# A change to a kernel

A Trainium2 kernel in raw Bass. Each change is traced through the code before it is run; then its result is given, and at the end why.

## The inputs

From the reference program:

~~~python
D_MODEL = 2048
BATCH = 1
SEQ = 256
DEPTH = 2
PLE_DIM = 256
EPS = 1e-6
RW_HEAD_DIM = 64
RW_WIDTH = D_MODEL // 4
RW_HEADS = RW_WIDTH // RW_HEAD_DIM
RW_DECAY_RANK = 32
RW_AAA_RANK = 32
RW_GATE_RANK = 96
RW_LN_EPS = 64e-5
RW_COLS = 3 * RW_WIDTH + RW_DECAY_RANK + RW_AAA_RANK + RW_GATE_RANK
GD_HEAD_DIM = 128
GD_WIDTH = 3 * D_MODEL // 8
GD_HEADS = GD_WIDTH // GD_HEAD_DIM
GD_CONV = 5
GD_CHUNK = 64
GD_COLS = 4 * GD_WIDTH + 4 * GD_HEADS
ML_V_DIM = 128
ML_QK_DIM = 64
ML_WIDTH = D_MODEL - RW_WIDTH - GD_WIDTH
ML_HEADS = ML_WIDTH // ML_V_DIM
ML_CHUNK = 64
ML_GATE_CAP = 15.0
ML_COLS = 2 * ML_HEADS * ML_QK_DIM + 2 * ML_WIDTH + 4 * ML_HEADS
N_IN = RW_COLS + GD_COLS + ML_COLS
D_FF = 11 * D_MODEL // 4
FFN_CONV = 3
kernel_name = "hybrid_rwkv7_gdn_mlstm_encoder"
~~~

The reference program's inputs, by name, type and shape:

~~~text
x: float32 [1, 256, 2048]
p: float32 [2, 1, 256, 256]
norm_mix: float32 [2, 2048]
w_in: float32 [2, 2048, 7120]
rw_shift_mu: float32 [2, 2, 1696]
rw_w0: float32 [2, 2, 512]
rw_w2: float32 [2, 2, 32, 512]
rw_a0: float32 [2, 2, 512]
rw_a2: float32 [2, 2, 32, 512]
rw_g2: float32 [2, 96, 512]
rw_k_k: float32 [2, 512]
rw_k_a: float32 [2, 512]
rw_r_k: float32 [2, 8, 64]
rw_ln_g: float32 [2, 512]
rw_ln_b: float32 [2, 512]
gd_conv_w: float32 [2, 5, 2304]
gd_a_log: float32 [2, 2, 6]
gd_dt_bias: float32 [2, 2, 6]
gd_norm_g: float32 [2, 128]
ml_i_bias: float32 [2, 2, 6]
ml_f_bias: float32 [2, 2, 6]
ml_norm_g: float32 [2, 768]
w_out: float32 [2, 2048, 2048]
norm_ffn: float32 [2, 2048]
w_up: float32 [2, 2048, 11264]
ffn_conv_w: float32 [2, 3, 11264]
ffn_conv_b: float32 [2, 11264]
w_down: float32 [2, 5632, 2048]
norm_ple: float32 [2, 2048]
w_ple_gate: float32 [2, 2048, 2048]
w_ple_proj: float32 [2, 256, 2048]
norm_final: float32 [2048]
~~~

## The kernel

This version passes the check below. Parts that the changes do not touch are left out, as marked.

~~~python
from contextlib import ExitStack
import math
import concourse.bass as bass
from concourse import mybir
from concourse.bass import ds
F32 = mybir.dt.float32
F32R = mybir.dt.float32r
BF16 = mybir.dt.bfloat16
I16 = mybir.dt.int16
ALU = mybir.AluOpType
ACT = mybir.ActivationFunctionType
AX_X = mybir.AxisListType.X
P = 128
# ... lines 14 to 17 left out
def trunk(nc, x, p, norm_mix, w_in, rw_shift_mu, rw_w0, rw_w2, rw_a0, rw_a2, rw_g2, rw_k_k, rw_k_a,
# ... lines 19 to 21 left out
    DEPTH, D, N_IN = w_in.shape
    T = x.shape[1]
    NT = T // P
    KT = D // P
# ... lines 26 to 34 left out
    FF = w_down.shape[1]
    FT = FF // P
    PLE = p.shape[3]
    assert NT == 2 and GP == MP and rw_a2.shape[2] == RD and 2 * RD <= 64 and GH % 2 == 0 and MH % 2 == 0
    RING, KS = 4, 2
    KSLOTS = KT // KS
# ... lines 41 to 54 left out
        if block[0] == "lora":
            return 2 * RD + P
        return sum(block[3]) if block[3] else (GT_W // 2 if block[0] == "gdt" else MT_W // 4)
    NO = D // 512
    NU = FT // 4
    SL_IN = 0
    SL_OUT = SL_IN + KSLOTS * NB
    SL_UP = SL_OUT + KSLOTS * NO
    SL_DOWN = SL_UP + 2 * KSLOTS * NU
# ... lines 64 to 69 stand in the diff
    rows, NR = {}, 0
    for name, n in (("norm0", KT), ("norm1", KT), ("norm2", KT), ("mu", 6 * RC), ("w0", 2 * RC), ("a0", 2 * RC),
                    ("k_k", RC), ("k_a", RC), ("r_k", RC), ("conv", TAPS * 3 * GH), ("fconv", FTAPS * 2 * FT),
                    ("fbias", 2 * FT), ("mu_wa", 2), ("mu_g", 2)):
        rows[name] = NR
        NR += n
    PT = -(-NR // P)
    with ExitStack() as ctx:
        def mono(ap, k=None):
            return ap.rearrange("p a c -> p (a c)")
# ... lines 80 to 89 left out
        H = sb("H", [P, NT, D])
        ring = sb("ring", [P, RING, KS, 512])
        whi = sb("whi", [P, RING, KS, 512], F32R)
        wlo = sb("wlo", [P, RING, KS, 512], F32R)
        u_place = place
        uhi = sb("uhi", [P, KT, T], F32R)
        ulo = sb("ulo", [P, KT, T], F32R)
        UA = at("UA", [P, KT, T], u_place)
        swa = UA[:, :, :].rearrange("p (k c d) t -> p k d c t", k=2, d=2)
        sc1_place = u_place + 4 * KT * T
# ... lines 100 to 114 left out
        small = sb("small", [P, 16])
# ... lines 116 to 119 left out
        pin = mono(heads[:, PT:PT + NT * PLE // P, :]).rearrange("p (t c) -> p t c", t=NT)
# ... lines 121 to 130 left out
        g_bytes = 4 * FT * T
        ghi = at("ghi", [P, FT, T], arena, F32R)
        glo = at("glo", [P, FT, T], arena + g_bytes, F32R)
# ... lines 134 to 136 left out
        TN = [sb(f"TN{d}", [P, 4, P]) for d in range(2)]
        TT = [sb(f"TT{d}", [P, 4, P]) for d in range(2)]
        XS = [sb(f"XS{d}", [P, 4, P]) for d in range(2)]
# ... lines 140 to 145 left out
        YB = sb("YB", [P, NT, D])
        assert arena + 2 * g_bytes <= place - 8 * D + 4 * RW
        projw = YB[:, :, :].rearrange("p k n -> p (k n)").rearrange("p (k n) -> p k n", k=PLE // P)
# ... lines 149 to 159 left out
        w2sb = YB[0:2 * RD, 0, RW:3 * RW].rearrange("p (d c) -> p d c", d=2)
        g2sb = YB[0:RG, 1, RW:2 * RW]
        ew = [YB[:, 1, RW + 3 * T * d:RW + 3 * T * (d + 1)].rearrange("p (k t) -> p k t", k=3) for d in range(2)]
        ch = YB[:, 0, RW:RW + 6 * T].rearrange("p (k t) -> p k t", k=6)
# ... lines 164 to 169 left out
        msq = mono(KB[1][:, :, :]).rearrange("p (k c) -> p k c", c=P)
# ... lines 171 to 174 left out
        pT = XS[0][:, :, :].rearrange("p a c -> p (a c)").rearrange("p (k t) -> p k t", t=T)
        ps = [ctx.enter_context(nc.psum_tensor(f"ps{i}", [P, 512], F32)) for i in range(8)]
        NAMES = """consts masks h_in rows_in mixp_in pin_in proj_in nf_in row_free mixp_free w2_in mln_in
            landed0 landed1 landed2 landed3 hi_ready lo_ready slot_done par_turned par_ready h_ready h_chunk rms_ready rstd_ready u_ready0 u_ready1 ut_psum ut_hi ut_ready
# ... lines 179 to 189 left out
        S = {n: sem(n) for n in NAMES}
# ... lines 191 to 246 left out
        def _(sp):
            for t in range(NT):
                sp.dma_start(H[:, t, :], x[0, t * P:(t + 1) * P, :]).then_inc(S["h_in"], 16)
            with sp.Fori(0, DEPTH) as L:
                base = sp.snap(L * SL)
                def load(slot, src, w, n):
                    sp.wait_ge(S["lo_ready"], n + (slot + 1))
                    sp.dma_start(ring[:, slot % RING, :, 0:w], src).then_inc(S[f"landed{slot % RING}"], 16)
# ... lines 255 to 262 left out
                for i, b in enumerate(blocks):
                    if i == 1:
                        sp.wait_ge(S["ut_ready"], L * 24 + 8)
# ... lines 266 to 281 left out
                sp.wait_ge(S["ut_ready"], L * 24 + 16)
                sp.dma_start(pin, p[L, 0].rearrange("(t q) c -> q t c", q=P)).then_inc(S["pin_in"], 16)
# ... lines 284 to 287 left out
                for i in range(NO):
                    if i == 1:
                        sp.wait_ge(S["ut_ready"], L * 24 + 24)
# ... lines 291 to 293 left out
            sp.wait_ge(S["h_ready"], 3 * DEPTH + 1)
            sp.dma_start(Z[:, 0:D], norm_final.partition_broadcast(P)).then_inc(S["nf_in"], 16)
            for t in range(NT):
                sp.wait_ge(S["fin_out"], t + 1)
                sp.dma_start(out[0, t * P:(t + 1) * P, :], YB[:, t, :]).then_inc(S["out_done"], 16)
            sp.wait_ge(S["out_done"], 16 * NT)
        @block.gpsimd
        def _(pool):
# ... lines 302 to 336 left out
            with pool.Fori(0, DEPTH) as L:
# ... lines 338 to 351 left out
                with pool.Fori(0, NU) as i:
# ... lines 353 to 355 left out
                    pool.tensor_copy(ghi[:, ds(i * 4, 4), :], up_buf(0))
                    pool.drain()
                    pool.tensor_tensor(glo[:, ds(i * 4, 4), :], up_buf(0), ghi[:, ds(i * 4, 4), :].bitcast(F32),
                                       ALU.subtract).then_inc(S["up_done"], 1)
        @block.tensor
        def _(pe):
            pe.sem_inc(S["slot_done"], RING)
            pe.sem_inc(S["lo_ready"], RING)
# ... lines 364 to 368 left out
            def turn(o_, a):
                n = a.shape[0]
                return pe.transpose(o_, a, ident[0:n, 0:n])
            def slot_wait(base, slot):
                pe.wait_ge(S["lo_ready"], base + (RING + slot + 1))
            def product(o_, a, b, first, last):
                mm(o_, a[0], b[0], first, False)
                mm(o_, a[0], b[1], False, False)
                return mm(o_, a[1], b[0], False, last)
            def wparts(slot, kk, lo, n):
                return tuple(w[:, slot % RING, kk, lo:lo + n] for w in (whi, wlo))
            def turn_rows(src, psum_sem):
                for g in range(4):
                    for t in range(NT):
                        if psum_sem == "ut_psum" and g % 2 == 0:
                            pe.wait_ge(S[f"u_ready{t}"], uq + (g // 2 + 1))
                        for c in range(4):
                            last = turn(ps[2 * g + t][:, c * P:(c + 1) * P], src[:, t, (4 * g + c) * P:(4 * g + c + 1) * P])
                        last.then_inc(S[psum_sem], 1)
            def token_product(hi, lo, slot0, base, kt, bank_of, before=None, after=None, at_slot=None):
                for i in range(NO):
                    if before:
                        before(i)
                    for k in range(kt // KS):
                        slot = slot0 + kt // KS * i + k
                        if at_slot:
                            at_slot(i, k)
                        slot_wait(base, slot)
                        for t in range(NT):
                            for kk in range(KS):
                                c = KS * k + kk
                                last = product(ps[bank_of(i, t)][:, :], (hi[:, c, t * P:(t + 1) * P], lo[:, c, t * P:(t + 1) * P]),
                                               wparts(slot, kk, 0, 512), c == 0, c == kt - 1)
                        last.then_inc(S["slot_done"], 1)
                    if after:
                        after(i)
            def rw_prepare(c, n, stage):
                if stage == 0:
                    pe.wait_ge(S["rw_sq"], n + 1)
                    mm(ps[7][:, 0:T], headones[:], ch[:, 2, :], True, True).then_inc(S["rw_ssq"], 1)
                    for t in range(NT):
                        last = turn(ps[3][:, t * P:(t + 1) * P], ch[:, 0, t * P:(t + 1) * P])
# ... lines 411 to 416 left out
            def invert_start(m2, d):
                pe.wait_ge(S["inv_t1"], m2 + (d + 1))
                for j in range(4):
                    last = turn(ps[4 * d + 1][:, j * P:(j + 1) * P], TT[d][:, j, :])
                last.then_inc(S["inv_t1p"], 1)
            def invert(m2, nt, between=None):
# ... lines 423 to 425 left out
                for lv in range(LEV):
                    for d in range(2):
# ... lines 428 to 431 left out
                        for j in range(4):
                            last = mm(ps[4 * d][:, j * P:(j + 1) * P], nt(d, j), TN[d][:, j, :], True, True)
# ... lines 434 to 442 left out
                            last = mm(ps[4 * d + 2][:, j * P:(j + 1) * P], XS[d][:, j, :], TT[d][:, j, :], True, True)
                        last.then_inc(S["inv_t"], 1)
                    if between and lv in between:
                        between[lv]()
            with pe.Fori(0, DEPTH) as L:
                base = pe.snap(L * SL)
                pe.wait_ge(S["h_ready"], L * 3 + 1)
                pe.wait_ge(S["rows_in"], L * ROWS_TOTAL + ROWS_TOTAL)
                for j in range(PT):
# ... lines 452 to 458 stand in the diff
                    if i >= 2:
                        pe.wait_ge(S["blk_evac"], nb + (i - 1))
                    g = 4 * (i % 2)
                    for k in range(KSLOTS):
                        slot = SL_IN + KSLOTS * i + k
                        if i == 0 and k % 2 == 0:
                            pe.wait_ge(S["ut_ready"], L * 24 + max(4, k + 2))
                        slot_wait(base, slot)
                        for c in range(len(tiles or ())):
                            off = 2 * RD * c if kind == "lora" else P * c
                            for kk in range(KS):
                                u = KS * k + kk
                                last = product(ps[g + c][:, 0:T], wparts(slot, kk, off, P), (uhi[:, u, :], ulo[:, u, :]),
                                               u == 0, u == KT - 1)
                        for t in range(0 if tiles else NT):
                            w = width((kind, b, c0, tiles))
                            for kk in range(KS):
                                u = KS * k + kk
                                last = product(ps[g + t][:, 0:w], (uhi[:, u, t * P:(t + 1) * P], ulo[:, u, t * P:(t + 1) * P]),
                                               wparts(slot, kk, 0, w), u == 0, u == KT - 1)
                        last.then_inc(S["slot_done"], 1)
# ... lines 480 to 502 left out
                def rw_pair(c, more):
# ... lines 504 to 517 left out
                    for d in range(2):
# ... lines 519 to 523 left out
                        for j in range(2):
                            last = turn(ps[4 * d + 3][:, T + j * P:T + (j + 1) * P], KB[d][:, j, F * P:(F + 1) * P])
# ... lines 526 to 588 left out
                for j, rowt in enumerate((TN[0], TT[0])):
                    rr = mono(rowt[0:MH, :, :], 4)
# ... lines 591 to 596 left out
                def ml_pair(n, n2, stage):
                    if stage == 1:
                        pe.wait_ge(S["ml_in"], n + 1)
                        for d in range(2):
                            for h in range(2):
                                last = mm(ps[4 * d + 3][:, h * T:(h + 1) * T], small[mh, 8 + h:9 + h].to_broadcast([MH, P]),
# ... lines 603 to 626 left out
                with pe.Fori(0, GP) as i:
# ... lines 628 to 631 left out
                    for j in range(2):
                        last = mm(ps[j][:, :], ones[:], mono(KB[j][:, :, :], 2), True, True)
                    last.then_inc(S["gd_ssq"], 1)
                    for h in range(2):
                        for t in range(NT):
                            last = turn(ps[2][:, (2 * h + t) * P:(2 * h + t + 1) * P], chg[:, h, t * P:(t + 1) * P])
                    last.then_inc(S["gd_vt"], 1)
                    pe.wait_ge(S["gd_qk"], n + 1)
                    for h in range(2):
                        for t in range(NT):
                            last = turn(ps[3][:, (2 * h + t) * P:(2 * h + t + 1) * P], AR[h][:, t, 0, :])
# ... lines 643 to 663 left out
                    for d in range(2):
# ... lines 665 to 667 left out
                        for h in range(2):
                            last = mm(ps[4 * d][:, h * P:(h + 1) * P], TT[d][:, 2 * h + F, :], TN[d][:, 2 * h + F, :], True, True)
# ... lines 670 to 693 left out
                        last.then_inc(S["gd_us"], 1)
                    for d in range(2):
                        B = 1 - FIRST[d]
                        pe.wait_ge(S["gd_usc"], n2 + (d + 1))
                        for h in range(2):
                            j = 2 * h + B
                            last = mm(ps[4 * d + 3][:, j * P:(j + 1) * P], scores[d][:, 3, j, :], KBt[d][:, h, :], True, True)
                        last.then_inc(S["gd_y"], 1)
                pe.wait_ge(S["gd_done"], L * GP + GP)
# ... lines 703 to 709 stand in the diff
                    n = pe.snap(L * NU + i)
                    la = pe.snap(base + i * (2 * KSLOTS))
                    for g in range(2):
                        pe.wait_ge(S["up_vconv" if g else "up_gconv"], n + 1)
                        for k in range(KSLOTS):
                            slot = SL_UP + KSLOTS * g + k
                            slot_wait(la, slot)
                            for c in range(4):
                                for kk in range(KS):
                                    u = KS * k + kk
                                    last = product(ps[4 * g + c][:, 0:T], wparts(slot, kk, c * P, P),
# ... lines 721 to 751 stand in the diff
            def a(o_, i_, f, **kw):
                return act.activation(o_, i_, f, **kw)
            def squares(n, i, junk):
                act.drain()
                act.wait_ge(S["h_chunk"], n + (i + 1))
                for t in range(NT):
                    k = NO * t + i
                    if t:
                        act.drain()
                    a(junk, H[:, t, 512 * i:512 * i + 512], ACT.Square, accum_out=ssum[:, k:k + 1])
            def rms(q):
                for t in range(NT):
                    act.drain()
                    a(small[:, 12:12 + NO], ssum[:, NO * t:NO * (t + 1)], ACT.Copy, accum_out=small[:, t:t + 1])
                act.drain()
                return a(small[:, 2:2 + NT], small[:, 0:NT], ACT.Sqrt, scale=1.0 / D, bias=epsb[:, 0:1])\
                    .then_inc(S["rms_ready"], 1)
            def normalise(q):
                act.wait_ge(S["rstd_ready"], q)
                for h in range(2):
                    cols = slice(h * D // 2, (h + 1) * D // 2)
                    a(YB[:, 1, cols], H[:, 1, cols], ACT.Copy, scale=small[:, 5:6]).then_inc(S["u_ready1"], 1)
            def rsqrt(o_, i_, scale, bias):
                a(o_, i_, ACT.Ln, scale=scale, bias=bias)
                act.drain()
                return a(o_, o_, ACT.Exp, scale=-0.5)
            def rw_prepare(n, n2, stage):
                if stage == 0:
# ... lines 780 to 782 left out
                    a(mono(Vt[:, 2:4, :], 2), ps[3][:, 0:T], ACT.Copy).then_inc(S["rw_vtc"], 1)
                if stage in (1, 2):
                    d = stage - 1
                    act.wait_ge(S["rw_cs"], n2 + stage)
                    a(ew[d][:, 0, :], cs[d][:, :], ACT.Exp, scale=-KAPPA)
                    a(ew[d][:, 1, :], cs[d][:, :], ACT.Exp, scale=KAPPA)
                    a(ew[d][:, 2, :], ew[d][:, 2, :], ACT.Exp, scale=-KAPPA)
                    a(mid[d][:, 3:4], mid[d][:, 2:3], ACT.Exp, scale=-KAPPA).then_inc(S["rw_exp"], 1)
            def t1(m2, between=None):
                for d in range(2):
                    act.wait_ge(S["inv_t1p"], m2 + (d + 1))
                    a(mono(TN[d][:, :, :], 4), ps[4 * d + 1][:, :], ACT.Copy).then_inc(S["inv_tn1"], 1)
                ml = act.snap(m2 * LEV)
                for lv in range(LEV):
                    for d in range(2):
                        if lv < LEV - 1:
                            act.wait_ge(S["inv_t"], ml + (2 * lv + d + 1))
                            a(mono(TN[d][:, :, :], 4), ps[4 * d + 1][:, :], ACT.Copy).then_inc(S["inv_tn"], 1)
                    if lv == LEV - 1:
                        act.wait_ge(S["inv_t"], ml + (2 * lv + 2))
                    a(mono(TT[1][:, :, :], 4), ps[6][:, :], ACT.Copy).then_inc(S["inv_tt1"], 1)
                    if between:
                        between(lv)
            def split_hi(base, landed, first, end):
                for slot in range(first, min(end, SL)):
                    w = slot_width(slot)
# ... lines 809 to 816 stand in the diff
                        if row is None:
                            last = a(uhi[:, 4 * g:4 * g + 4, t * P:(t + 1) * P], bank, ACT.Copy)
                        for c in range(4 if row is not None else 0):
                            k = 4 * g + c
                            last = a(uhi[:, k, t * P:(t + 1) * P], bank[:, c, :], ACT.Copy, scale=par[:, row + k:row + k + 1])
                        last.then_inc(S[hi_sem], 1)
            for i in range(NO - 1):
                squares(0, i, mono(XS[1][:, :, :]))
            with act.Fori(0, DEPTH) as L:
                sl = act.snap(L * SL)
                la = act.snap(L * (16 * SL // RING))
                split_hi(sl, la, 0, AHEAD)
                squares(act.snap(L * (3 * NO)), NO - 1, mono(XS[1][:, :, :]))
                rms(L * 3 + 1)
                normalise(L * 3 + 1)
                NSC = sum(b[0] in ("rw", "lora", "gdq") for b in blocks)
                act.wait_ge(S["par_ready"], L + 1)
                turned_hi("ut_psum", "ut_hi", act.snap(L * 24), rows["norm0"])
                def activated(i):
# ... lines 836 to 839 left out
                    if kind == "lora":
                        a(zlora[0:RD, 0, :], zlora[0:RD, 0, :], ACT.Tanh)
                        a(zlora[0:RG, 1, :], zlora[0:RG, 1, :], ACT.Sigmoid).then_inc(S["lora_act"], 1)
# ... lines 843 to 848 left out
                    if kind == "mlt":
                        z = zmt[:, :, max(MW, MT_W // 4 * b):min(2 * MW, MT_W // 4 * (b + 1))]
                        a(z, z, ACT.Sigmoid).then_inc(S["ml_sig"], 1)
                for i, (kind, b, c0, tiles) in enumerate(blocks):
                    end = SL_IN + KSLOTS * (i + 1)
                    split_hi(sl, la, end - KSLOTS + AHEAD, end + AHEAD)
# ... lines 855 to 858 left out
                    act.wait_ge(S["slot_done"], sl + (RING + end))
                    for c, w in enumerate(tiles):
# ... lines 861 to 864 left out
                        else:
                            col = rows["conv"] + TAPS // 2 * 3 * GH + 3 * b + c
                            sc, dst = par[:, col:col + 1], zgd[:, 3 * b + c, :]
                        last = a(dst, ps[4 * (i % 2) + c][0:w, 0:T], ACT.Copy, scale=sc)
                    last.then_inc(S["blk_scaled"], 1)
                for j, nm in enumerate(("w0", "a0")):
                    for c in range(RC):
                        act.wait_ge(S["lora_psum"], L * 8 + (4 * j + c + 1))
                        for d in range(2):
                            col = rows[nm] + RC * d + c
                            last = a(swa[:, j, d, c, :], ps[4 * j + c][:, d * T:(d + 1) * T], ACT.Sigmoid,
# ... lines 876 to 882 left out
                def gate_factors(lv):
                    if lv == 1:
                        act.wait_ge(S["gd_sp"], L + 1)
                        a(gpar[:, 1, :], gpar[:, 1, :], ACT.Exp)
                        a(gx[:, 1, :, :], gx[:, 1, :, :], ACT.Exp, scale=-1.0)
# ... lines 888 to 890 left out
                        a(gy[:, 1, :, :], gy[:, 0, :, :], ACT.Tanh, scale=1.0 / ML_GATE_CAP).then_inc(S["ml_tanh"], 1)
                    if lv == 3:
                        act.wait_ge(S["ml_f"], L + 1)
                        fg = gy[:, 1, :, 2 * MH:4 * MH]
                        a(fg, fg, ACT.Exp, scale=-1.0)
# ... lines 896 to 920 left out
                a(mgates[:, 2, :, :], mgates[:, 1, :, :], ACT.Exp, scale=-1.0).then_inc(S["ml_expm"], 1)
                def ml_pair(n2, lv):
                    if lv == 2:
                        for d in range(2):
                            act.wait_ge(S["ml_arg"], n2 + (d + 1))
                            a(ml_flat(d), ml_flat(d), ACT.Exp, scale=-1.0).then_inc(S["ml_d"], 1)
                with act.Fori(0, GP) as i:
# ... lines 928 to 931 left out
                    for j in range(2):
                        a(mono(ewg[j], 2), ps[j][:, :], ACT.Ln, bias=epsb[:, 0:1])
                    act.drain()
                    for j in range(2):
                        last = a(ewg[j], ewg[j], ACT.Exp, scale=-0.5)
                    last.then_inc(S["gd_rn"], 1)
                    act.wait_ge(S["gd_vt"], n + 1)
                    a(mono(Vt, 4), ps[2][:, :], ACT.Copy).then_inc(S["gd_vtc"], 1)
                    act.wait_ge(S["gd_kt"], n + 1)
                    a(mono(OT, 4), ps[3][:, :], ACT.Copy).then_inc(S["gd_ktc"], 1)
# ... lines 942 to 945 left out
                    for src, dst, lo, done in (("gd_u", ufg, 0, "gd_uf"), ("gd_us", KBt, T, "gd_usc")):
# ... lines 947 to 949 left out
                        for d in range(2):
                            act.wait_ge(S[src], n2 + (d + 1))
                            a(mono(dst[d][:, :, :], 2), ps[4 * d][:, lo:lo + T], ACT.Copy).then_inc(S[done], 1)
                    act.wait_ge(S["gd_ss"], n + 1)
                    rsqrt(st[:, 2, :], st[:, 1, :], 1.0 / P, epsb[:, 0:1]).then_inc(S["gd_rstd"], 1)
                turned_hi("yt_psum", "yt_hi", act.snap(L * 8))
                for i in range(NO):
                    split_hi(sl, la, SL_OUT + KSLOTS * i + AHEAD, SL_OUT + KSLOTS * (i + 1) + AHEAD)
                    squares(act.snap(L * (3 * NO) + NO), i, mono(XS[1][:, :, :]))
                rms(L * 3 + 2)
                normalise(L * 3 + 2)
                turned_hi("ut_psum", "ut_hi", act.snap(L * 24 + 8), rows["norm1"])
                with act.Fori(0, NU) as i:
                    n = act.snap(L * NU + i)
                    sli = act.snap(L * SL + i * (2 * KSLOTS))
                    lai = act.snap(L * (16 * SL // RING) + i * (16 * 2 * KSLOTS // RING))
                    for g in range(2):
                        end = SL_UP + KSLOTS * (g + 1)
                        split_hi(sli, lai, end - KSLOTS + AHEAD, end + AHEAD)
                        if g == 0:
                            act.wait_ge(S["up_done"], n + 1)
                        act.wait_ge(S["slot_done"], sli + (RING + end))
                        for c in range(4):
                            tap = rows["fconv"] + FTAPS // 2 * 2 * FT + FT * g + c
                            bias = rows["fbias"] + FT * g + c
                            last = a(up_buf(g)[:, c, :], ps[4 * g + c][:, 0:T], ACT.Identity, scale=par[:, ds(i * 4 + tap, 1)],
                                     bias=par[:, ds(i * 4 + bias, 1)])
                        last.then_inc(S["up_vact" if g else "up_gact"], 1)
# ... lines 978 to 997 stand in the diff
        @block.vector
        def _(v):
            v.wait_ge(S["consts"], 1)
            v.wait_ge(S["h_in"], 16 * NT)
            v.sem_inc(S["h_ready"], 1)
            v.sem_inc(S["h_chunk"], NO)
            MUL, ADD, SUB, MAX, MIN = ALU.mult, ALU.add, ALU.subtract, ALU.max, ALU.min
            def norm(q):
                v.wait_ge(S["rms_ready"], q)
                v.reciprocal(small[:, 4:4 + NT], small[:, 2:2 + NT]).then_inc(S["rstd_ready"], 1)
                v.drain()
                for h in range(2):
                    cols = slice(h * D // 2, (h + 1) * D // 2)
                    v.tensor_scalar(YB[:, 0, cols], H[:, 0, cols], small[:, 4:5], None, MUL).then_inc(S["u_ready0"], 1)
            def split_lo(base, first, end):
                for slot in range(first, min(end, SL)):
                    w = slot_width(slot)
# ... lines 1015 to 1022 stand in the diff
                        if row is None:
                            last = v.tensor_tensor(ulo[:, 4 * g:4 * g + 4, t * P:(t + 1) * P], bank,
                                                   uhi[:, 4 * g:4 * g + 4, t * P:(t + 1) * P].bitcast(F32), SUB)
                        for c in range(4 if row is not None else 0):
                            k = 4 * g + c
                            last = v.scalar_tensor_tensor(ulo[:, k, t * P:(t + 1) * P], bank[:, c, :], par[:, row + k:row + k + 1],
                                                          uhi[:, k, t * P:(t + 1) * P].bitcast(F32), MUL, SUB)
                        last.then_inc(S[ready_sem], 1)
            def add_taps(groups):
                for k in range(len(groups[0][2])):
                    for psum, z, taps in groups:
                        off, w = taps[k]
                        lo, hi = max(0, -off), T - max(0, off)
                        last = v.scalar_tensor_tensor(z[:, lo:hi], psum[:, lo + off:hi + off], w, z[:, lo:hi], MUL, ADD)
# ... lines 1037 to 1051 stand in the diff
                v.tensor_tensor(TT[d][:, :, :], nt, bmid(lev[1 - d][:, 0, :], 4), MUL).then_inc(S["inv_t1"], 1)
            def invert(m2, between=None):
                ml = v.snap(m2 * LEV)
                for lv in range(LEV):
                    for d in range(2):
                        v.wait_ge(S["inv_x"], ml + (2 * lv + d + 1))
                        v.tensor_tensor(XS[d][:, :, :], third(ps[4 * d][:, :], 4), bmid(lev[d][:, lv + 1, :], 4), MUL)\
                            .then_inc(S["inv_xs"], 1)
                    v.wait_ge(S["inv_t"], ml + (2 * lv + 1))
                    v.tensor_copy(mono(TT[0][:, :, :], 4), ps[2][:, :]).then_inc(S["inv_tt0"], 1)
                    if between:
                        between(lv)
            def head_squares(fam, sq):
# ... lines 1065 to 1067 left out
                v.tensor_reduce(st[:, 1, :], sq, AX_X, ADD).then_inc(S[fam + "_ss"], 1)
            def head_out(i, n, fam, gain, gate, col):
# ... lines 1070 to 1076 left out
                for t in range(NT):
                    last = v.tensor_tensor(YB[:, t, ds(i * T + col, T)].rearrange("p (h c) -> p h c", h=2), o4[:, :, t, :],
                                           gate(t), MUL)
                last.then_inc(S[fam + "_done"], 1)
            with v.Fori(0, DEPTH) as L:
                sl = v.snap(L * SL)
                split_lo(sl, 0, AHEAD)
# ... lines 1084 to 1087 left out
                for dst, m0, m1, k in ((0, rows["mu"], rows["mu"] + 3 * RC, 3 * RC), (3 * RC, rows["mu_wa"], rows["mu_wa"] + 1, 1),
                                       (3 * RC + 1, rows["mu_g"], rows["mu_g"] + 1, 1)):
                    v.tensor_tensor(mu_mid[:, dst:dst + k], par[:, m0:m0 + k], par[:, m1:m1 + k], ADD)
                v.drain()
                v.tensor_scalar(mu_mid[:, :], mu_mid[:, :], -1.0, 1.0, MUL, ADD).then_inc(S["par_ready"], 1)
                norm(L * 3 + 1)
                turned_lo("ut_hi", "ut_ready", v.snap(L * 24), rows["norm0"])
                nsc = 0
                NSC = sum(b[0] in ("rw", "lora", "gdq") for b in blocks)
                for i, (kind, b, c0, tiles) in enumerate(blocks):
                    g = 4 * (i % 2)
                    end = SL_IN + KSLOTS * (i + 1)
                    split_lo(sl, end - KSLOTS + AHEAD, end + AHEAD)
                    if kind in ("rw", "lora", "gdq"):
                        nsc += 1
                        v.wait_ge(S["blk_scaled"], L * NSC + nsc)
                        groups = []
                        for c, w in enumerate(tiles):
                            if kind == "gdq":
                                z = zgd[:, 3 * b + c, :]
                                cols = [(k - TAPS // 2, rows["conv"] + k * 3 * GH + 3 * b + c) for k in range(TAPS) if k != TAPS // 2]
                            elif kind == "rw":
                                z = zrw[:, RC * b + c, :]
                                cols = [(-1, rows["mu"] + RC * b + c), (1, rows["mu1"] + RC * b + c)]
                            else:
                                z = zlora[0:w, c, :]
                                m = rows[("mu_wa", "mu_g")[c]]
                                cols = [(-1, m), (1, m + 1)]
                            groups.append((ps[g + c][0:w, :], z, [(o_, par[0:w, m:m + 1]) for o_, m in cols]))
                        last = add_taps(groups)
                    else:
                        v.wait_ge(S["slot_done"], sl + (RING + end))
# ... lines 1120 to 1134 left out
                def rw_prepare(c, n, stage):
                    r_, k_, v_ = zrw[:, c, :], zrw[:, c + RC, :], zrw[:, c + 2 * RC, :]
                    def pcol(name):
                        return par[:, ds(c + rows[name], 1)]
# ... lines 1139 to 1143 left out
                    if stage in (1, 2):
# ... lines 1145 to 1148 left out
                        for t in range(NT):
# ... lines 1150 to 1152 left out
                            v.tensor_tensor_scan(o_, i_, i_, 0.0, ADD, ALU.bypass)
# ... lines 1154 to 1162 left out
                        v.tensor_tensor(mid[d][:, 2:3], cs[d][:, e:e + 1], mid[d][:, 1 - F:2 - F], ADD)
# ... lines 1164 to 1227 left out
                def rw_pair(c, more):
# ... lines 1229 to 1242 left out
                    for d in range(2):
                        v.wait_ge(S["rw_pv"], n2 + (d + 1))
                        v.tensor_copy(rf[d][:, 0, :], ps[4 * d + 3][:, 0:P])
                        v.tensor_copy(mono(KBt[d][:, :, :], 2), ps[4 * d + 3][:, T:2 * T]).then_inc(S["rw_rf"], 1)
# ... lines 1247 to 1273 left out
                    v.tensor_reduce(st[:, 1, :], q4, AX_X, ADD).then_inc(S["rw_var"], 1)
# ... lines 1275 to 1284 left out
                    v.tensor_tensor(YB[:, :, ds(c * P, P)], tt, sgate[:, :, ds(c * P, P)], MUL).then_inc(S["rw_done"], 1)
# ... lines 1286 to 1313 left out
                v.tensor_tensor(m_r, F_r, M_r, ADD).then_inc(S["ml_rows"], 1)
# ... lines 1315 to 1317 left out
                def ml_pair(i, n, n2, stage):
                    if stage == 0:
# ... lines 1320 to 1324 left out
                        v.tensor_copy(small[0:MH, 8:10], ident[0:MH, ds(i * 2, 2)]).then_inc(S["ml_in"], 1)
# ... lines 1326 to 1341 left out
                    if stage in (4, 5):
# ... lines 1343 to 1354 left out
                        v.reciprocal(st[:, 0, :], st[:, 0, :])
# ... lines 1356 to 1360 left out
                with v.Fori(0, GP) as i:
# ... lines 1362 to 1390 left out
                    for d in range(2):
# ... lines 1392 to 1398 left out
                        v.tensor_tensor(scores[d][:, 2, :, :], scores[d][:, 2, :, :], bmid(ident[:, :], 4), ADD)\
# ... lines 1400 to 1404 left out
                    for d in range(2):
                        F = FIRST[d]
                        v.wait_ge(S["inv_t"], m2 * LEV + (2 * LEV - 1 + d))
                        for h in range(2):
                            for t in range(NT):
                                v.tensor_scalar(TN[d][:, 2 * h + t, :], Vt[:, 2 * h + t, :], gs[:, 20 + 2 * t + d, h:h + 1], None, MUL)
# ... lines 1411 to 1414 left out
                    v.tensor_tensor(OL, OL, msq, ADD)
                    head_squares("ml", msq)
                    for d in range(2):
                        v.wait_ge(S["gd_state"], n2 + (d + 1))
                        v.tensor_copy(mono(S0g[d], 2), ps[4 * d + 1][:, 0:T]).then_inc(S["gd_s0"], 1)
                    for d in range(2):
                        B = 1 - FIRST[d]
                        v.wait_ge(S["gd_ks"], n2 + (d + 1))
                        for h in range(2):
                            v.scalar_tensor_tensor(rf[d][:, h, :], ps[4 * d + 2][:, h * P:(h + 1) * P], gs[:, 4 + 2 * B + d, h:h + 1],
                                                   TN[d][:, 2 * h + B, :], MUL, ADD)
# ... lines 1426 to 1432 left out
                    for d in range(2):
                        v.wait_ge(S["gd_y"], n2 + (d + 1))
                        if d == 0:
                            v.tensor_copy(mono(OL, 4), ps[3][:, :])
                        else:
                            v.tensor_tensor(mono(OL, 4), mono(OL, 4), ps[7][:, :], ADD)
                        v.drain()
                        ob = o4[:, :, 1 - FIRST[d], :]
                        v.tensor_tensor(ob, ob, XS[d][:, 2:4, :], ADD)
# ... lines 1442 to 1446 left out
                turned_lo("yt_hi", "yt_ready", v.snap(L * 8))
                residual(SL_OUT, KT, sl)
                norm(L * 3 + 2)
                turned_lo("ut_hi", "ut_ready", v.snap(L * 24 + 8), rows["norm1"])
                with v.Fori(0, NU) as i:
                    n = v.snap(L * NU + i)
                    sli = v.snap(L * SL + i * (2 * KSLOTS))
                    for g in range(2):
                        end = SL_UP + KSLOTS * (g + 1)
                        split_lo(sli, end - KSLOTS + AHEAD, end + AHEAD)
                        if g == 1:
                            v.wait_ge(S["up_silu"], n + 1)
                        v.wait_ge(S["up_vact" if g else "up_gact"], n + 1)
                        groups = []
                        for c in range(4):
                            taps = [(k - FTAPS // 2, par[:, ds(i * 4 + (rows["fconv"] + k * 2 * FT + FT * g + c), 1)])
                                    for k in range(FTAPS) if k != FTAPS // 2]
# ... lines 1464 to 1478 stand in the diff
                        s_ = mono(TN[t][:, :, :], 4)
                        v.tensor_tensor(s_, s_, ps[4 * (i % 2) + 2 + t][:, :], MUL)
                    v.drain()
                    for t in range(NT):
                        hh = H[:, t, 512 * i:512 * i + 512]
                        last = v.tensor_tensor(hh, hh, mono(TN[t][:, :, :], 4), ADD)
                    last.then_inc(S["h_chunk"], 1)
                v.drain().then_inc(S["h_ready"], 1)
            v.wait_ge(S["rms_ready"], 3 * DEPTH + 1)
            v.reciprocal(small[:, 4:4 + NT], small[:, 2:2 + NT])
            v.wait_ge(S["nf_in"], 16)
            v.drain()
            for t in range(NT):
                v.scalar_tensor_tensor(YB[:, t, :], H[:, t, :], small[:, 4 + t:5 + t], Z[:, 0:D], MUL, MUL).then_inc(S["fin_out"], 1)
# ... lines 1493 to 1512 left out
~~~

## The check

Each version is built for the chip and then run in the instruction-level simulator with its race detector on. The run must end, and the outputs must be finite and agree with the reference within bounds. A version can fail by a data race, a semaphore race, a deadlock, NaN or inf, wrong values, a read of memory that it has not written, or a refusal by the build. The simulator fills memory that was never written with NaN and refuses most reads of bytes that still belong to an earlier tile.

## Change 1, to the kernel above

~~~diff
--- before.py
+++ after.py
@@ -64,6 +64,7 @@
     SL_PLE = SL_DOWN + NO * FT // KS
     SL = SL_PLE + KSLOTS * NO
     AHEAD = RING - 1
+    TURN_SLOT = 3
     def slot_width(slot):
         return width(blocks[slot // KSLOTS]) if slot < SL_OUT else 512
     assert SL % RING == 0 and all(s % RING == 0 for s in (SL_OUT, SL_UP, SL_DOWN, SL_PLE, 2 * KSLOTS))
@@ -452,7 +453,7 @@
                     last = turn(ps[j // 4][:, (j % 4) * P:(j % 4 + 1) * P], prow[:, j, :])
                 last.then_inc(S["par_turned"], 1)
                 pe.wait_ge(S["par_ready"], L + 1)
-                uq = pe.snap(L * 6)
+                uq = pe.snap(L * 4)
                 turn_rows(YB, "ut_psum")
                 nb = pe.snap(L * NB)
                 for i, (kind, b, c0, tiles) in enumerate(blocks):
@@ -703,7 +704,7 @@
                 turn_rows(YB, "yt_psum")
                 pe.wait_ge(S["yt_ready"], L * 8 + 8)
                 token_product(uhi, ulo, SL_OUT, base, KT, lambda i, t: 2 * i + t)
-                uq = pe.snap(L * 6 + 2)
+                uq = pe.snap(L * 4 + 2)
                 turn_rows(YB, "ut_psum")
                 with pe.Fori(0, NU) as i:
                     pe.wait_ge(S["ut_ready"], L * 24 + 16)
@@ -721,31 +722,41 @@
                                                    (uhi[:, u, :], ulo[:, u, :]), u == 0, u == KT - 1)
                             last.then_inc(S["slot_done"], 1)
                 pe.wait_ge(S["up_gconv"], L * NU + (NU + 1))
-                def last_channels(i, k):
+                def turn_chunk(g):
+                    pe.wait_ge(S["h_chunk"], L * (3 * NO) + (2 * NO + g + 1))
+                    for t in range(NT):
+                        for c in range(4):
+                            last = turn(ps[2 * g + t][:, c * P:(c + 1) * P], H[:, t, (4 * g + c) * P:(4 * g + c + 1) * P])
+                        last.then_inc(S["ut_psum"], 1)
+                def between_slots(i, k):
                     if i == 0 and k == (FT - 4) // KS:
                         pe.wait_ge(S["up_done"], L * NU + (NU + 1))
-                token_product(ghi, glo, SL_DOWN, base, FT, lambda i, t: 2 * i + t, at_slot=last_channels)
-                uq = pe.snap(L * 6 + 4)
-                turn_rows(YB, "ut_psum")
-                pe.wait_ge(S["ut_ready"], L * 24 + 24)
-                pe.wait_ge(S["pin_in"], L * 16 + 16)
-                for k in range(PLE // P):
-                    for t in range(NT):
-                        last = turn(ps[7][:, (2 * k + t) * P:(2 * k + t + 1) * P], pin[:, t, k * P:(k + 1) * P])
-                last.then_inc(S["p_turned"], 1)
-                pe.wait_ge(S["pt_ready"], L + 1)
+                    if i > 0 and k == TURN_SLOT:
+                        turn_chunk(i - 1)
+                token_product(ghi, glo, SL_DOWN, base, FT, lambda i, t: 2 * i + t, at_slot=between_slots)
+                turn_chunk(NO - 1)
+                def channels(i, k):
+                    if i == 0 and k % 2 == 0:
+                        pe.wait_ge(S["ut_ready"], L * 24 + (16 + max(4, k + 2)))
+                    if i == 0 and k == KSLOTS - 1:
+                        pe.wait_ge(S["pin_in"], L * 16 + 16)
+                        for kk in range(PLE // P):
+                            for t in range(NT):
+                                last = turn(ps[7][:, (2 * kk + t) * P:(2 * kk + t + 1) * P], pin[:, t, kk * P:(kk + 1) * P])
+                        last.then_inc(S["p_turned"], 1)
                 def before(i):
                     if i >= 2:
                         pe.wait_ge(S["h_chunk"], L * (3 * NO) + (3 * NO + i - 1))
                 def after(i):
                     if i == 0:
                         pe.wait_ge(S["proj_in"], L * 16 + 16)
+                        pe.wait_ge(S["pt_ready"], L + 1)
                     for t in range(NT):
                         for k in range(PLE // P):
                             last = mm(ps[4 * (i % 2) + 2 + t][:, :], pT[:, k, t * P:(t + 1) * P],
                                       projw[:, k, 512 * i:512 * i + 512], k == 0, k == PLE // P - 1)
                     last.then_inc(S["ple_psum"], 1)
-                token_product(uhi, ulo, SL_PLE, base, KT, lambda i, t: 4 * (i % 2) + t, before, after)
+                token_product(uhi, ulo, SL_PLE, base, KT, lambda i, t: 4 * (i % 2) + t, before, after, channels)
         @block.scalar
         def _(act):
             act.wait_ge(S["consts"], 1)
@@ -809,8 +820,8 @@
                     act.wait_ge(S[f"landed{slot % RING}"], landed + 16 * (slot // RING + 1))
                     act.wait_ge(S["slot_done"], base + (slot + 1))
                     a(whi[:, slot % RING, :, 0:w], ring[:, slot % RING, :, 0:w], ACT.Copy).then_inc(S["hi_ready"], 1)
-            def turned_hi(psum_sem, hi_sem, q8, row=None):
-                for g in range(4):
+            def turned_hi(psum_sem, hi_sem, q8, row=None, groups=range(4)):
+                for g in groups:
                     for t in range(NT):
                         act.wait_ge(S[psum_sem], q8 + (2 * g + t + 1))
                         bank = third(ps[2 * g + t][:, :], 4)
@@ -978,20 +989,27 @@
                         if g == 0:
                             act.wait_ge(S["up_gconv"], n + 2)
                             a(up_buf(0), up_buf(0), ACT.Silu).then_inc(S["up_silu"], 1)
+                hq, uq = act.snap(L * (3 * NO) + 2 * NO), act.snap(L * 24 + 16)
                 for i in range(NO):
-                    split_hi(sl, la, SL_DOWN + FT // KS * i + AHEAD, SL_DOWN + FT // KS * (i + 1) + AHEAD)
-                    squares(act.snap(L * (3 * NO) + 2 * NO), i, YB[:, 1, 0:512])
+                    first = SL_DOWN + FT // KS * i + AHEAD
+                    split_hi(sl, la, first, first + TURN_SLOT)
+                    if i:
+                        squares(hq, i - 1, YB[:, 1, 0:512])
+                        turned_hi("ut_psum", "ut_hi", uq, rows["norm2"], (i - 1,))
+                    split_hi(sl, la, first + TURN_SLOT, first + FT // KS)
+                turned_hi("ut_psum", "ut_hi", uq, rows["norm2"], (NO - 1,))
+                squares(hq, NO - 1, YB[:, 1, 0:512])
                 rms(L * 3 + 3)
-                normalise(L * 3 + 3)
-                turned_hi("ut_psum", "ut_hi", act.snap(L * 24 + 16), rows["norm2"])
                 for i in range(NO):
                     end = SL_PLE + KSLOTS * (i + 1)
                     split_hi(sl, la, end - KSLOTS + AHEAD, end + AHEAD)
                     if i:
                         squares(act.snap(L * (3 * NO) + 3 * NO), i - 1, mono(XS[1][:, :, :]))
+                    else:
+                        act.wait_ge(S["rstd_ready"], L * 3 + 3)
                     act.wait_ge(S["slot_done"], sl + (RING + end))
                     for t in range(NT):
-                        last = a(mono(TN[t][:, :, :], 4), ps[4 * (i % 2) + t][:, :], ACT.Sigmoid)
+                        last = a(mono(TN[t][:, :, :], 4), ps[4 * (i % 2) + t][:, :], ACT.Sigmoid, scale=small[:, 4 + t:5 + t])
                     last.then_inc(S["ple_sig"], 1)
             squares(3 * NO * DEPTH, NO - 1, mono(XS[1][:, :, :]))
             rms(3 * DEPTH + 1)
@@ -1015,8 +1033,8 @@
                     v.wait_ge(S["hi_ready"], base + (slot + 1))
                     v.tensor_tensor(wlo[:, slot % RING, :, 0:w], ring[:, slot % RING, :, 0:w],
                                     whi[:, slot % RING, :, 0:w].bitcast(F32), SUB).then_inc(S["lo_ready"], 1)
-            def turned_lo(hi_sem, ready_sem, q8, row=None):
-                for g in range(4):
+            def turned_lo(hi_sem, ready_sem, q8, row=None, groups=range(4)):
+                for g in groups:
                     for t in range(NT):
                         v.wait_ge(S[hi_sem], q8 + (2 * g + t + 1))
                         bank = third(ps[2 * g + t][:, :], 4)
@@ -1037,15 +1055,17 @@
                     if k < len(groups[0][2]) - 1:
                         v.drain()
                 return last
+            def add_residual(i, end, sl):
+                v.wait_ge(S["slot_done"], sl + (RING + end))
+                for t in range(NT):
+                    hh = H[:, t, 512 * i:512 * i + 512]
+                    last = v.tensor_tensor(hh, hh, ps[2 * i + t][:, :], ADD)
+                last.then_inc(S["h_chunk"], 1)
             def residual(slot0, kt, sl):
                 for i in range(NO):
                     end = slot0 + kt // KS * (i + 1)
                     split_lo(sl, end - kt // KS + AHEAD, end + AHEAD)
-                    v.wait_ge(S["slot_done"], sl + (RING + end))
-                    for t in range(NT):
-                        hh = H[:, t, 512 * i:512 * i + 512]
-                        last = v.tensor_tensor(hh, hh, ps[2 * i + t][:, :], ADD)
-                    last.then_inc(S["h_chunk"], 1)
+                    add_residual(i, end, sl)
                 v.drain().then_inc(S["h_ready"], 1)
             def invert_start(d, nt):
                 v.drain()
@@ -1464,15 +1484,24 @@
                             groups.append((ps[4 * g + c], up_buf(g)[:, c, :], taps))
                         last = add_taps(groups)
                         last.then_inc(S["up_vconv" if g else "up_gconv"], 1)
-                residual(SL_DOWN, FT, sl)
-                norm(L * 3 + 3)
-                turned_lo("ut_hi", "ut_ready", v.snap(L * 24 + 16), rows["norm2"])
-                v.wait_ge(S["p_turned"], L + 1)
-                v.tensor_copy(pT[:, :, :].rearrange("p k t -> p (k t)"), ps[7][:, :])
-                v.drain().then_inc(S["pt_ready"], 1)
+                uq = v.snap(L * 24 + 16)
+                for i in range(NO):
+                    first = SL_DOWN + FT // KS * i + AHEAD
+                    split_lo(sl, first, first + TURN_SLOT)
+                    if i:
+                        turned_lo("ut_hi", "ut_ready", uq, rows["norm2"], (i - 1,))
+                    split_lo(sl, first + TURN_SLOT, first + FT // KS)
+                    add_residual(i, SL_DOWN + FT // KS * (i + 1), sl)
+                v.drain().then_inc(S["h_ready"], 1)
+                turned_lo("ut_hi", "ut_ready", uq, rows["norm2"], (NO - 1,))
+                v.wait_ge(S["rms_ready"], L * 3 + 3)
+                v.reciprocal(small[:, 4:4 + NT], small[:, 2:2 + NT]).then_inc(S["rstd_ready"], 1)
                 for i in range(NO):
                     end = SL_PLE + KSLOTS * (i + 1)
                     split_lo(sl, end - KSLOTS + AHEAD, end + AHEAD)
+                    if i == 0:
+                        v.wait_ge(S["p_turned"], L + 1)
+                        v.tensor_copy(pT[:, :, :].rearrange("p k t -> p (k t)"), ps[7][:, :]).then_inc(S["pt_ready"], 1)
                     v.wait_ge(S["ple_sig"], L * NO + (i + 1))
                     v.wait_ge(S["ple_psum"], L * NO + (i + 1))
                     for t in range(NT):
~~~

### Trace

1. Hunks in order.
   - `TURN_SLOT = 3` is new.
   - PE: `uq` steps by 4 a layer (first hunk) and `L * 4 + 2` (second).
   - PE: `turn_chunk(g)` transposes H into ps[2g], ps[2g+1] inside the down product. `channels` waits on `ut_ready` and turns `pin` into ps[7] inside the PLE product. The `pt_ready` wait moves into `after(0)`.
   - Act: `turned_hi` takes groups. The down loop splits its slot range around squares and turned_hi. `normalise` is gone for norm 3, and Sigmoid gets `scale=small[:, 4 + t:5 + t]`.
   - DVE: `turned_lo` takes groups and `add_residual` is factored out. The down loop is interleaved, a bare reciprocal replaces `norm`, and the pT copy moves into PLE trip 0.

2. Constants: KT=16, KS=2, KSLOTS=8, NO=4, FT=44, so 22 slots per down trip. RING=4, AHEAD=3.

3. Does `u_ready` still count right? DVE `norm` and Act `normalise` each add 2 per call, and there are now two calls a layer. Waits are `uq + (g // 2 + 1)`, so L*4+1 and +2, then L*4+3 and +4. The printed final norm calls neither function. Consistent.

4. Is the h_chunk value in `turn_chunk` right? The initial increment is 4 and each layer adds 12. At layer L the count is 12L+4, and after the output residual 12L+8. The wait `L*(3*NO) + (2*NO+g+1)` is 12L+9+g, met exactly by add_residual(g). That increment sits on the t=1 add, which read ps[2g+1]; the t=0 add precedes it on the strict FIFO DVE. H chunk g and both banks are therefore free when PE turns. `h_ready` still gets three increments a layer.

5. Can a transpose disturb an open accumulation? At i=1, k=3, product 1 is open in ps[2], ps[3], and turn_chunk(0) writes ps[0], ps[1]. At i=3 the product is in ps[6], ps[7], and turn_chunk(2) writes ps[4], ps[5]. After the loop turn_chunk(3) writes ps[6], ps[7]. By the Trainium skill's PSUM page, has_written is cleared only within the written bank, so the running sums survive. No later down trip returns to a turned bank.

6. Deadlock in the down loop, trip i=1, slots written relative to SL_DOWN.
   - DVE in trip 0 splits slots 3..24, then add_residual(0) waits for slots 0..21 done. Slot 24's hi half needs slot 20 done, which PE reaches freely.
   - PE runs 22, 23, 24 (k=0..2) with lo halves ready, then waits for h_chunk at k=3. DVE supplies it without needing slot 25.
   - Act splits 25..27. Slot 27 needs 23 done, which is k=1, before the turn. Then squares(0) waits on the same h_chunk, and turned_hi waits on ut_psum, which turn_chunk gives.
   - DVE splits 25..27, then turned_lo waits on ut_hi. PE continues with 25..27. Slot 28's hi half follows turned_hi and needs 24 done.

   No cycle. Trip 3 has the same shape, ending its splits at SL_DOWN+90 = SL_PLE+2, exactly where the PLE range `end - KSLOTS + AHEAD` starts. No slot is skipped or split twice.

7. Are uhi and ulo free when trip 1 overwrites them? The down product reads ghi and glo only. Act waited `slot_done, sli + (RING + end)` for the last up slot, and DVE reaches this point through `up_vact`. All readers from the up product are done. `up_buf` is left out, but its printed Pool readers finish before `up_done`, which PE awaits at i=0, k=20, before add_residual(0) can run.

8. Does each bank pass properly from Act to DVE? `turned_hi` increments ut_hi after its four copies of a bank, and only then does `turned_lo` read that bank while Act takes the next. The bank is not shared at one time.

9. PLE gates. `channels(0,k)` waits 16 + {4,4,6,8} at k=0,2,4,6. Slots k=0,1 need u 0..3 (count 2), k=2,3 need 4, k=4,5 need 6, k=6,7 need 8. All are covered. PLE trip 0 writes ps[0], ps[1], whose readers end by count 2. `pin` goes into ps[7] at k=7, after count 8 was awaited at k=6. `after(0)` writes ps[2], ps[3], also free. Trip 1 writes ps[4..7]; ps[7] was copied out before pt_ready, awaited in after(0).

10. Could the moved pT copy deadlock? DVE first splits SL_PLE+3..+10. Slot +10's hi half needs slot +6 done. PE finishes +6 before the pin turn at k=7 and needs pt_ready only after slot +7. Loading +10 needs lo of +6 and the SP `ut_ready` wait of 24, already met. The increment rides on the copy itself, so it marks completion. pT lies in XS[0], which the arena may share with glo; p_turned follows the whole down product on PE. Squares use XS[1].

11. Junk against projw. Act now issues `squares(hq, NO - 1, YB[:, 1, 0:512])` after turned_hi(3), so ut_ready 24 no longer covers that write. projw spans all of YB. Could the projection DMA land under the junk write? Its line is left out. The printed wait `if i == 1: ... ut_ready, L * 24 + 24` sits where it plausibly goes, after trip 0's loads. Load SL_PLE+7 waits `lo_ready, n + (slot + 1)`, hence lo of SL_PLE+3. DVE issues that lo after `v.wait_ge(S["rms_ready"], L * 3 + 3)`. Act's rms drains after squares before it increments. The write therefore precedes the DMA in that position.

12. The scale operand. Each output row is a token, so sigmoid(rstd_t · (H·norm2)W) equals the old value, and `small[:, 4+t]` is a legal [P,1] scale. Its writer is the reciprocal, incrementing rstd_ready; Act waits L*3+3 in trip 0, after three increments a layer. The next overwrite follows a later rms on Act. Act's wait follows split_hi of +3..+10, which needs only PE progress and SP; DVE's reciprocal precedes its own splits. No cycle.

13. Names and closures: `channels` uses kk inside, keeping k; `last` is assigned before use; `uq` on each engine is local. `token_product` takes before, after, at_slot positionally in that order.

14. Weighing: counts, banks, ring order and arithmetic all agree. The riskiest new access is the late squares write into YB, closed by the `rms_ready` wait ahead of lo SL_PLE+3, with the DMA's own line unseen. The forecast is a pass.

Verdict before the run: it passes the check (chance of passing: 86 in 100).

### Result

The version passed the check. It also gave the right result on a Trainium2 chip.

## Why change 1 passed

A near version read memory that it had not written, or went out of bounds:

~~~text
RuntimeError: Attempt to read data for sbuf tensor glo_88 (id: 45) accessed memory that's potentially conflicting with
  - XS0_96 (line 85, 
~~~

From that version to this one:

~~~diff
--- before.py
+++ after.py
@@ -732,11 +732,4 @@
                     if i == 0 and k == (FT - 4) // KS:
                         pe.wait_ge(S["up_done"], L * NU + (NU + 1))
-                        pe.wait_ge(S["pin_in"], L * 16 + 16)
-                        for kk in range(PLE // P):
-                            for t in range(NT):
-                                last = turn(ps[7][:, (2 * kk + t) * P:(2 * kk + t + 1) * P], pin[:, t, kk * P:(kk + 1) * P])
-                        last.then_inc(S["p_turned"], 1)
-                    if i == NO - 1 and k == 0:
-                        pe.wait_ge(S["pt_ready"], L + 1)
                     if i > 0 and k == TURN_SLOT:
                         turn_chunk(i - 1)
@@ -746,4 +739,10 @@
                     if i == 0 and k % 2 == 0:
                         pe.wait_ge(S["ut_ready"], L * 24 + (16 + max(4, k + 2)))
+                    if i == 0 and k == KSLOTS - 1:
+                        pe.wait_ge(S["pin_in"], L * 16 + 16)
+                        for kk in range(PLE // P):
+                            for t in range(NT):
+                                last = turn(ps[7][:, (2 * kk + t) * P:(2 * kk + t + 1) * P], pin[:, t, kk * P:(kk + 1) * P])
+                        last.then_inc(S["p_turned"], 1)
                 def before(i):
                     if i >= 2:
@@ -752,4 +751,5 @@
                     if i == 0:
                         pe.wait_ge(S["proj_in"], L * 16 + 16)
+                        pe.wait_ge(S["pt_ready"], L + 1)
                     for t in range(NT):
                         for k in range(PLE // P):
@@ -1491,7 +1491,4 @@
                     if i:
                         turned_lo("ut_hi", "ut_ready", uq, rows["norm2"], (i - 1,))
-                    if i == 1:
-                        v.wait_ge(S["p_turned"], L + 1)
-                        v.tensor_copy(pT[:, :, :].rearrange("p k t -> p (k t)"), ps[7][:, :]).then_inc(S["pt_ready"], 1)
                     split_lo(sl, first + TURN_SLOT, first + FT // KS)
                     add_residual(i, SL_DOWN + FT // KS * (i + 1), sl)
@@ -1503,4 +1500,7 @@
                     end = SL_PLE + KSLOTS * (i + 1)
                     split_lo(sl, end - KSLOTS + AHEAD, end + AHEAD)
+                    if i == 0:
+                        v.wait_ge(S["p_turned"], L + 1)
+                        v.tensor_copy(pT[:, :, :].rearrange("p k t -> p (k t)"), ps[7][:, :]).then_inc(S["pt_ready"], 1)
                     v.wait_ge(S["ple_sig"], L * NO + (i + 1))
                     v.wait_ge(S["ple_psum"], L * NO + (i + 1))
~~~

The easiest place to break it is the DVE copy into `pT`. `pT` is a view of `XS[0]`, and the near version's message names a read of `glo_88` conflicting with `XS0_96`, so the two share bytes. PE reads `glo` through all four trips of the down product, in `token_product(ghi, glo, SL_DOWN, ...)`.

This version keeps the copy behind `v.wait_ge(S["p_turned"], L + 1)`, in PLE trip 0. PE increments `p_turned` only in `channels`, at `k == KSLOTS - 1` of that trip. The Trainium skill's TensorE page says matmuls complete in program order, so every down matmul has read `glo` by then. `pt_ready`, awaited in `after(0)`, then orders the copy before the products that read `pT`.

The near version turned `pin` at i = 0, k = 20 and copied `pT` in DVE trip 1, after `turned_lo` of chunk 0. PE still had the rest of trip 1 and trips 2 and 3 to read from `glo`, so the copy overwrote live operands. A semaphore ordered that copy after `p_turned`, but not after the last `glo` read. The deciding rule is the message's refusal of such a read. On a chip the same overwrite would likely give wrong sums (not run).

The trace in hindsight. The forecast was right. Step 10 decided it: "pT lies in XS[0], which the arena may share with glo; p_turned follows the whole down product on PE". It guessed the overlap, since the layout is left out; the message confirms it. The weighing ranked the YB write as riskiest instead.

Step 6 is false in "SL_PLE+2, exactly where the PLE range `end - KSLOTS + AHEAD` starts": SL_DOWN+90 is SL_PLE+2, the last slot split, and the range starts at SL_PLE+3. Its conclusion, none skipped or repeated, holds.

Step 11 rested on the left-out projection DMA and its guessed place; the pass shows no fault reported there. Step 7 rested on the left-out `up_buf`.

To carry over. When a copy into a buffer that shares bytes with a live matmul operand is moved earlier, check that its semaphore is raised after the last read of that operand, and not merely after the copy's own source is ready.
